# Two transformer layers with latent and differential attention and routed experts

A Trainium2 kernel in raw Bass, and a series of changes to it. Each change is traced through the code, then its result is given.

SP streams weight pieces of 2048 columns from HBM into slots of `raw`: three slots while the attention and dense layers run, then eleven for the experts. The scalar engine copies each piece that is to be split into a high part in `wh`, the vector engine subtracts to get the low part in `wl`, and the tensor engine multiplies with `mm3`, three matmuls per product. In the expert phase a loop over eight experts gathers tokens with a selection matrix, runs 33 pieces, and scatters the result through PSUM banks 5 and 6, from which the vector engine adds into `acc`. A second pass runs when an expert holds more than 128 tokens. The engines are ordered by semaphores with running counts, such as `w_hi`, `w_lo`, `w_used`, `scat_ps` and `acc_done`.

## The inputs

The reference program's inputs, by name, type and shape:

~~~text
x: float32 [1, 256, 1024]
c: float32 [1, 1024]
ctx: float32 [1, 256, 1024]
c_ctx: float32 [1024]
ev_mod_w: float32 [1, 1024, 6144]
ev_mod_b: float32 [1, 6144]
ev_norm_g: float32 [1, 4, 1024]
ev_w_in: float32 [1, 1024, 2240]
ev_conv_w: float32 [1, 3, 512]
ev_q_norm_g: float32 [1, 384]
ev_w_uq: float32 [1, 384, 768]
ev_kv_norm_g: float32 [1, 256]
ev_w_ukv: float32 [1, 256, 1024]
ev_w_out: float32 [1, 1024, 1024]
ev_ffn_gate: float32 [1, 1024, 2816]
ev_ffn_up: float32 [1, 1024, 2816]
ev_ffn_down: float32 [1, 2816, 1024]
od_mod_w: float32 [1, 1024, 6144]
od_mod_b: float32 [1, 6144]
od_norm_g: float32 [1, 4, 1024]
od_w_in: float32 [1, 1024, 2560]
od_lambda: float32 [1, 4, 64]
od_subln_g: float32 [1, 128]
od_w_out: float32 [1, 1024, 1024]
od_router: float32 [1, 1024, 8]
od_exp_gate: float32 [1, 8, 1024, 2816]
od_exp_up: float32 [1, 8, 1024, 2816]
od_exp_down: float32 [1, 8, 2816, 1024]
~~~

## The kernel

This version passes the check below. Parts that the changes do not touch are left out, as marked.

~~~python
import math
from contextlib import ExitStack
import concourse.bass as bass
import numpy as np
from concourse import mybir
ALU = mybir.AluOpType
ACT = mybir.ActivationFunctionType
AX = mybir.AxisListType
F32 = mybir.dt.float32
F32R = mybir.dt.float32r
I32 = mybir.dt.int32
P = 128
D = 1024
KD = D // P
TL = 256
T = 512
FF = 2816
NF = FF // P
NE = 8
EPS = 1e-6
HEADS = 4
QR, KVR = 3, 2
MLA_SCALE = (128 + 64) ** -0.5
DH = 6
DIFF_SCALE = 64 ** -0.5
LAM_INIT = 0.8 - 0.6 * math.exp(-0.3)
PIECE = 2048
P_MOD_A = 0
P_WIN = 8
P_MOD_B = 17
P_MOD_O = 33
P_WOUT = 57
P_MOE = 108
PER_EXPERT = 33
MOE_PIECES = NE * PER_EXPERT
EARLY_SLOTS = 3
SLOTS = 11
SPLITS = 3
AHEAD = SPLITS
S_WIN, S_WOUT, S_GU, S_DOWN, S_OIN, S_OOUT, S_MOE = 0, 9, 13, 35, 46, 56, 60
def piece_of(s):
    return P_WIN + s if s < S_WOUT else P_WOUT + s - S_WOUT
VEC = {}
# ... lines 44 to 48 left out
NVEC = _at
NORMS = [(KD, T), (QR, T), (KVR, T), (KD, T), (KD, T), (KD, T), (KD, T), (KD, TL), (KD, TL), (KD, TL)]
N_E1, N_Q, N_KV, N_EY, N_E2, N_EF, N_O1, N_OY, N_O2, N_OF = range(10)
NDIM = [D, QR * P, KVR * P] + [D] * 7
def chunks_before(n):
    return sum(k for k, _ in NORMS[:n])
RES_BEFORE = {N_E1: 0, N_EY: 0, N_E2: 2 * KD, N_EF: 2 * KD, N_O1: 4 * KD, N_OY: 4 * KD, N_O2: 5 * KD, N_OF: 5 * KD}
def expert_order():
    order = [("gu", 0, 0), ("gu", 0, 1)]
    for g in range(1, 11):
        order += [("gu", g, 0), ("gu", g, 1), ("d", g - 1, 0)]
    return order + [("d", 10, 0)]
ORDER = expert_order()
def build(nc, x_d, vec_d, cst_d, rope_d, dft_d, uq_d, ukv_d, w_d, out_d):
    with ExitStack() as ctx:
        def sb(name, shape, dt=F32):
            return ctx.enter_context(nc.sbuf_tensor(name, shape, dt))
        sems = {}
        def sem(name):
            if name not in sems:
                sems[name] = ctx.enter_context(nc.semaphore(name))
            return sems[name]
        ps = ctx.enter_context(nc.psum_tensor("ps", [P, 8, 512], F32))
# ... lines 72 to 99 left out
        def area(at, *dims):
            n = int(np.prod(dims))
            v = raw[:, H0 + at:H0 + at + n]
            if len(dims) == 2:
                v = v.rearrange("p (a b) -> p a b", a=dims[0])
            if len(dims) == 3:
                v = v.rearrange("p (a b c) -> p a b c", a=dims[0], b=dims[1])
            return v
# ... lines 108 to 141 left out
        yh, yl = (a[:, 6:8, :].rearrange("p a b -> p (a b)") for a in (ah, al))
        acc = x[:, :, TL:T]
        silu_t = lambda g: sq[:, 0, (g % 2) * 256:(g % 2 + 1) * 256]
        hh = lambda g: sq[:, 1, (g % 2) * 256:(g % 2 + 1) * 256]
        def vc(name, a=0, b=None):
            o, w = VEC[name]
            return vec[:, o + a:o + (w if b is None else b)]
        vecs_loaded, x_loaded, even_loaded, odd_loaded = map(sem, ("vecs_loaded", "x_loaded", "even_loaded", "odd_loaded"))
        landed = [sem(f"landed{i}") for i in range(SLOTS)]
# ... lines 151 to 158 left out
        def ordinal(s):
            return s if s < S_DOWN else s - (S_OIN - S_DOWN)
        def evacs(s, who):
            return sum(w == who for w in evac_by[:ordinal(s) + 1])
        def slot_of(i):
            return i % EARLY_SLOTS if i < P_MOE else (i - P_MOE) % SLOTS
        def landings(i):
            return i // EARLY_SLOTS + 1
        early_landings = [P_MOE // EARLY_SLOTS] * EARLY_SLOTS + [0] * (SLOTS - EARLY_SLOTS)
        def slot(n):
            return raw[:, n * PIECE:(n + 1) * PIECE]
        block = ctx.enter_context(nc.Block())
        NK = chunks_before(len(NORMS))
        @block.sync
        def _(sp):
            sp.dma_start(vec[:, :], vec_d).then_inc(vecs_loaded, 16)
            sp.dma_start(x[:, :, :], x_d).then_inc(x_loaded, 16)
            sp.dma_start(cst[:, :, :], cst_d).then_inc(sem("cst_loaded"), 16)
            sp.dma_start(rope[:, :, :], rope_d).then_inc(sem("rope_loaded"), 16)
            sp.dma_start(uq, uq_d).then_inc(sem("uq_loaded"), 16)
            sp.dma_start(ukv, ukv_d).then_inc(sem("ukv_loaded"), 16)
            split_index = {piece_of(s): s for s in range(S_MOE)}
            for i in range(P_MOE):
                if i == piece_of(S_OIN) + 5:
                    sp.wait_ge(sem("y2_used"), 1)
                    sp.dma_start(dftc, dft_d[:, 0:256]).then_inc(sem("dftc_loaded"), 16)
                    sp.dma_start(dftt, dft_d[:, 256:1280].rearrange("p (a b) -> p a b", a=4)).then_inc(sem("dftt_loaded"), 16)
                if i >= EARLY_SLOTS:
                    last = i - EARLY_SLOTS
                    if last in split_index:
                        sp.wait_ge(w_lo, split_index[last] + 1)
                    else:
                        sp.wait_ge(mod_used, last + 1 if last < P_WIN else last + 1 - 9)
                sp.dma_start(slot(slot_of(i)), w_d[i]).then_inc(landed[slot_of(i)], 16)
            for j in range(SLOTS):
                if j < EARLY_SLOTS:
                    sp.wait_ge(w_lo, S_MOE - EARLY_SLOTS + j + 1)
                if j == EARLY_SLOTS:
                    sp.wait_ge(sem("tok_lo"), 2)
                sp.dma_start(slot(j), w_d[P_MOE + j]).then_inc(landed[j], 16)
            with sp.Fori(0, NE - 1) as e:
                for r in range(PER_EXPERT):
                    sp.wait_ge(w_lo, S_MOE + PER_EXPERT * e + r + 1)
                    sp.dma_start(slot(r % SLOTS), w_d[bass.ds(PER_EXPERT * e + (P_MOE + SLOTS + r), 1)].rearrange("o p n -> (o p) n")
                                 ).then_inc(landed[r % SLOTS], 16)
            for j in range(PER_EXPERT * (NE - 1) + SLOTS, MOE_PIECES + AHEAD):
                sp.wait_ge(w_lo, S_MOE + j - SLOTS + 1)
                sp.dma_start(slot(j % SLOTS), w_d[P_MOE + j]).then_inc(landed[j % SLOTS], 16)
            sp.wait_ge(sem("count_ready"), 1)
            most = sp.value_load(cnt[0:1, 0:1], min_val=0, max_val=TL)
            with sp.If(most > P):
                with sp.Fori(0, NE) as e:
                    for r in range(AHEAD, PER_EXPERT + AHEAD):
                        sp.wait_ge(w_lo, S_MOE + MOE_PIECES - SLOTS + r + 1 + PER_EXPERT * e)
                        sp.dma_start(slot(r % SLOTS), w_d[bass.ds(PER_EXPERT * e + (P_MOE + r), 1)].rearrange("o p n -> (o p) n")
                                     ).then_inc(landed[r % SLOTS], 16)
            for k in range(KD):
                sp.wait_ge(res_done, RES_BEFORE[N_OF] + k + 1)
                sp.dma_start(out_d[:, k, :], x[:, k, 0:TL]).then_inc(sem("stored"), 16)
            sp.wait_ge(sem("stored"), 16 * KD)
        @block.scalar
        def _(act):
            chain = [0]
            def link(ins):
                chain[0] += 1
                ins.then_inc(sem("act_chain"), 1)
                act.wait_ge(sem("act_chain"), chain[0])
            done = [0]
            def split(upto):
                while done[0] <= min(upto, S_MOE - 1):
                    s = done[0]
                    i = piece_of(s)
                    act.wait_ge(landed[slot_of(i)], 16 * landings(i))
                    if s >= SPLITS:
                        act.wait_ge(w_used, s - SPLITS + 1)
                    act.activation(wh[:, s % SPLITS, :], slot(slot_of(i)), ACT.Copy).then_inc(w_hi, 1)
                    done[0] += 1
            def squares(n, src, ready=None):
                K, W = NORMS[n]
# ... lines 238 to 244 left out
            def root(n):
                K, W = NORMS[n]
                act.wait_ge(ssq_done, chunks_before(n) + K)
                if n:
                    act.wait_ge(t_ready, chunks_before(n))
                act.activation(rinv[:, 0:W], ps[:, 4, 0:W], ACT.Sqrt, bias=eps[:, 0:1], scale=1.0 / NDIM[n]).then_inc(root_ready, 1)
            def modulate(n, m, layer, which, shift, dst=None):
                K, W = NORMS[n]
                modv = (mod0, mod1)[layer]
                for k in range(K):
                    j = chunks_before(n) + k
                    act.wait_ge(t_ready, j + 1)
                    b = tmp[j % 2] if dst is None else dst(k)
                    for c in range(W // TL):
                        act.activation(b[:, c * TL:(c + 1) * TL], b[:, c * TL:(c + 1) * TL], ACT.Identity,
                                       bias=modv[:, shift + k, c:c + 1],
                                       scale=scl[:, layer, which, k, c:c + 1]).then_inc(mod_h, 1)
                    if dst is None:
                        act.wait_ge(mod_h, 2 * (KD * m + k + 1))
                        act.activation(ah[:, k, 0:W], b[:, 0:W], ACT.Copy).then_inc(mod_hi, 1)
# ... lines 265 to 301 left out
            def attention(name, units, exp, out):
                s_ = lambda k: sem(f"{name}_{k}")
                for i in range(len(units) + 2):
                    if i < len(units):
                        act.wait_ge(s_("negmax"), i + 1)
                        if i >= 2:
                            act.wait_ge(s_("turned"), i - 1)
                        exp(i).then_inc(s_("exp"), 1)
                    if 1 <= i <= len(units):
                        u = i - 1
                        n = units[u][2]
# ... lines 313 to 321 left out
            def exp_e(i):
                n = units[i][2]
                return act.activation(pr_e[:, i % 2, 0:n], ps[:, i % 2, 0:n], ACT.Exp, bias=small[:, 16 + i:17 + i],
                                      scale=MLA_SCALE, accum_out=small[:, 32 + i:33 + i])
            def out_e(u):
                h, j, _, _ = units[u]
                act.activation(ah[:, HEADS + h, j * P:(j + 1) * P], ps[:, 4 + u % 2, 0:P], ACT.Copy
                               ).then_inc(sem("mla_ohi"), 1)
# ... lines 330 to 350 left out
            def hidden_hi(f):
                if f >= 2:
                    if f % 2 == 0:
                        act.wait_ge(sem("f_used"), f // 2)
                    else:
                        act.wait_ge(w_used, S_DOWN + (f - 1) // 2)
                act.wait_ge(evac_dve, evacs(S_GU + f, "dve"))
                act.activation(sh[:, f % 2, :], hid[:, f, :], ACT.Copy).then_inc(sem("hid_hi"), 1)
# ... lines 359 to 399 left out
            def exp_o(i):
                for m in range(2):
                    ins = act.activation(pr_o[:, i % 2, m, :], ps[:, 2 * (i % 2) + m, :], ACT.Exp,
                                         bias=small[:, 16 + 2 * i + m:17 + 2 * i + m], scale=DIFF_SCALE,
                                         accum_out=small[:, 40 + 2 * i + m:41 + 2 * i + m])
                return ins
            def out_o(u):
                h, j, _, _ = ounits[u]
                act.activation(o_o[:, h, j * P:(j + 1) * P], ps[:, 6 + u % 2, 0:P], ACT.Copy).then_inc(sem("diff_out"), 1)
            attention("diff", ounits, exp_o, out_o)
            act.wait_ge(sem("diff_out"), len(ounits))
            act.activation(o_sq[:, :, :].rearrange("p a b -> p (a b)"), o_o[:, :, :].rearrange("p a b -> p (a b)"),
                           ACT.Square).then_inc(sem("osq_ready"), 1)
# ... lines 413 to 437 left out
            def gathered(idx):
                act.wait_ge(sem("xh_ps"), idx)
                act.activation(xeh[:, :, :].rearrange("p a b -> p (a b)"),
                               ps[:, 5:7, :].rearrange("p a b -> p (a b)"), ACT.Copy).then_inc(sem("xe_h"), 1)
            def experts(ps_no):
                base, gb, ab = S_MOE + MOE_PIECES * ps_no, 88 * ps_no, 9 * ps_no
                def split_q(e, q):
                    n = q % SLOTS
                    act.wait_ge(landed[n], 3 * 16 * e + 16 * (early_landings[n] + 24 * ps_no + q // SLOTS + 1))
                    act.wait_ge(w_used, PER_EXPERT * e + base + q - SPLITS + 1)
                    act.activation(wh[:, q % SPLITS, :], slot(n), ACT.Copy).then_inc(w_hi, 1)
                if ps_no == 0:
                    for q in range(AHEAD):
                        split_q(0, q)
                gathered(ab + 1)
                with act.Fori(0, NE) as e:
                    for q, (kind, g, half) in enumerate(ORDER):
# ... lines 455 to 464 left out
                        turned = {3: 0, 4: 1}.get(q, g + 1 if kind == "d" and 1 <= g <= 9 else None)
                        if turned is not None:
                            act.wait_ge(sem("hid_T"), 11 * e + (gb + turned + 1))
                            act.activation(sh[:, turned % 2, 0:256], ps[:, 4, 0:256], ACT.Copy).then_inc(sem("hT_hi"), 1)
                        if q == 4:
                            act.wait_ge(sem("selT_ps"), e + (8 * ps_no + 1))
                            act.activation(selT, ps[:, 7, 0:TL], ACT.Copy)
                            act.activation(gslot, ps[:, 7, TL:TL + 1], ACT.Copy).then_inc(sem("selT_ready"), 1)
                        if q == 31:
                            gathered(e + (ab + 2))
            experts(0)
            act.wait_ge(sem("count_ready"), 1)
            most = act.value_load(cnt[0:1, 0:1], min_val=0, max_val=TL)
            with act.If(most > P):
                experts(1)
            squares(N_OF, lambda k: acc[:, k, :], lambda k: act.wait_ge(sem("acc_final"), 1))
            root(N_OF)
        @block.vector
        def _(dve):
            chain = [0]
            def link(ins):
                chain[0] += 1
                ins.then_inc(sem("dve_chain"), 1)
                dve.wait_ge(sem("dve_chain"), chain[0])
            done = [0]
            def split(upto):
                while done[0] <= min(upto, S_MOE - 1):
                    s = done[0]
                    dve.wait_ge(w_hi, s + 1)
                    dve.tensor_tensor(wl[:, s % SPLITS, :], slot(slot_of(piece_of(s))), wh[:, s % SPLITS, :].bitcast(F32),
                                      ALU.subtract).then_inc(w_lo, 1)
                    done[0] += 1
            def inverse(n):
                W = NORMS[n][1]
                dve.wait_ge(root_ready, n + 1)
                dve.reciprocal(rinv[:, 0:W], rinv[:, 0:W]).then_inc(rinv_ready, 1)
                dve.wait_ge(rinv_ready, n + 1)
            def normed(n, src, dst, k):
                dve.tensor_tensor(dst, src, rinv[:, 0:NORMS[n][1]], ALU.mult).then_inc(t_ready, 1)
            def modulate(n, m, dst=None):
                K, W = NORMS[n]
                inverse(n)
                dve.wait_ge(res_done, RES_BEFORE[n])
                for k in range(K + 1):
                    if k < K:
                        j = chunks_before(n) + k
                        if k >= 2 and dst is None:
                            dve.wait_ge(mod_lo, KD * m + k - 1)
                        normed(n, x[:, k, 0:W], tmp[j % 2] if dst is None else dst(k), k)
                    if k and dst is None:
                        j = chunks_before(n) + k - 1
                        dve.wait_ge(mod_hi, KD * m + k)
                        dve.tensor_tensor(al[:, k - 1, 0:W], tmp[j % 2][:, 0:W], ah[:, k - 1, 0:W].bitcast(F32),
                                          ALU.subtract).then_inc(mod_lo, 1)
            def residual(n, src, layer, which):
                K, W = NORMS[n]
# ... lines 521 to 535 left out
            def flat(v):
                return v.rearrange("p a b -> p (a b)")
            def take_modulation(layer, lo, hi, bank):
                modv = (mod0, mod1)[layer]
                link(dve.tensor_tensor(flat(modv[:, lo:hi, :]), ps[:, bank, 2 * lo:2 * hi],
                                       vc(f"mod_b{layer}", 2 * lo, 2 * hi), ALU.add))
            def scale_pre(layer, which, chunk):
                modv = (mod0, mod1)[layer]
                return dve.scalar_tensor_tensor(out=flat(scl[:, layer, which, :, :]), in0=flat(modv[:, chunk:chunk + KD, :]),
                                                scalar=1.0, in1=vc(f"norm{layer}", 16 * which, 16 * which + 16),
                                                op0=ALU.add, op1=ALU.mult)
            def scale_post(layer, which, chunk):
                modv = (mod0, mod1)[layer]
                return dve.tensor_tensor(flat(scl[:, layer, which, :, :]), flat(modv[:, chunk:chunk + KD, :]),
                                         vc(f"norm{layer}", 16 * which, 16 * which + 16), ALU.mult)
# ... lines 551 to 594 left out
            def conv_lo(c):
                dve.wait_ge(sem("conv_hi"), c + 1)
                dve.tensor_tensor(al[:, c, :], tmp[c % 2], ah[:, c, :].bitcast(F32), ALU.subtract).then_inc(sem("conv_lo"), 1)
# ... lines 598 to 615 left out
            def rotate(dst, turned, w, signal, buf, heads):
                t = tmp[buf][0:w, 0:heads * TL].rearrange("p (h t) -> p h t", h=heads)
                for h in range(heads):
                    dve.tensor_tensor(t[:, h, :], turned[:, h, :], sinb[0:w, :], ALU.mult)
                    ins = dve.tensor_tensor(dst[:, h, :], dst[:, h, :], cosb[0:w, :], ALU.mult)
                link(ins)
                dve.tensor_tensor(dst, dst, t, ALU.add).then_inc(signal, 1)
# ... lines 623 to 629 left out
            def attention(name, units, scale, scaled, out):
                s_ = lambda k: sem(f"{name}_{k}")
                nm = 1 if name == "mla" else 2
                sums = 32 if name == "mla" else 40
                for i in range(len(units) + 2):
                    if i < len(units):
                        n = units[i][2]
                        dve.wait_ge(s_("scores"), i + 1)
# ... lines 638 to 644 left out
                    if i >= 2:
                        out(i - 2)
                    if i < len(units):
                        dve.wait_ge(s_("exp"), i + 1)
                        cols = slice(sums + nm * i, sums + nm * (i + 1))
# ... lines 650 to 652 left out
            def scaled_e(i):
                n = units[i][2]
                return dve.tensor_scalar(pr_e[:, i % 2, 0:n], pr_e[:, i % 2, 0:n], small[:, 32 + i:33 + i], None, ALU.mult)
            def out_e(u):
                h, j, _, _ = units[u]
                cols = slice(j * P, (j + 1) * P)
                dve.wait_ge(sem("mla_ohi"), u + 1)
                dve.tensor_tensor(al[:, HEADS + h, cols], ps[:, 4 + u % 2, 0:P], ah[:, HEADS + h, cols].bitcast(F32),
                                  ALU.subtract).then_inc(sem("mla_out"), 1)
# ... lines 662 to 676 left out
            def hidden_lo(f):
                dve.wait_ge(sem("hid_hi"), f + 1)
                dve.tensor_tensor(sl[:, f % 2, :], hid[:, f, :], sh[:, f % 2, :].bitcast(F32), ALU.subtract
                                  ).then_inc(sem("hid_lo"), 1)
# ... lines 681 to 705 left out
            def scaled_o(i):
                at = 40 + 2 * i
                link(dve.tensor_scalar(small[:, at + 1:at + 2], small[:, at + 1:at + 2], small[:, 7:8], None, ALU.mult))
                link(dve.tensor_scalar(pr_o[:, i % 2, 0, :], pr_o[:, i % 2, 0, :], small[:, at:at + 1], None, ALU.mult))
                return dve.scalar_tensor_tensor(out=pr_o[:, i % 2, 0, :], in0=pr_o[:, i % 2, 1, :],
                                                scalar=small[:, at + 1:at + 2], in1=pr_o[:, i % 2, 0, :],
                                                op0=ALU.mult, op1=ALU.add)
# ... lines 713 to 726 left out
            def two(at):
                return small[:, at:at + 2]
            def eight(at):
                return small[:, at:at + 16].rearrange("p (t e) -> p t e", t=2)
# ... lines 731 to 749 left out
            link(dve.scalar_tensor_tensor(out=flat(L), in0=flat(oh), scalar=-3.0e38, in1=flat(L), op0=ALU.mult, op1=ALU.add))
            pick(L, v2, oh2)
            dve.tensor_tensor(small[:, 2:4], v2, v1, ALU.subtract).then_inc(sem("top_diff"), 1)
            dve.wait_ge(sem("top_exp"), 1)
            link(dve.tensor_scalar(v1, small[:, 4:6], 1.0, None, ALU.add))
            link(dve.reciprocal(v1, v1))
            link(dve.tensor_tensor(v2, small[:, 4:6], v1, ALU.mult))
            for t in range(2):
                ins = dve.tensor_scalar(gates[:, t, :], oh[:, t, :], v1[:, t:t + 1], None, ALU.mult)
            link(ins)
            for t in range(2):
                ins = dve.scalar_tensor_tensor(out=gates[:, t, :], in0=oh2[:, t, :], scalar=v2[:, t:t + 1],
                                               in1=gates[:, t, :], op0=ALU.mult, op1=ALU.add)
            link(ins)
            dve.tensor_tensor(flat(oh), flat(oh), flat(oh2), ALU.add).then_inc(sem("mask_ready"), 1)
            link(dve.memset(flat(rg[:, :, :]), -1.0))
            for t in range(2):
                ins = dve.tensor_copy(rg[:, 0:NE, 2 + t], gates[:, t, :])
            dve.wait_ge(sem("rank_ps"), 1)
            link(dve.scalar_tensor_tensor(out=flat(t_), in0=ps[:, 4, 16:32], scalar=1.0, in1=flat(oh), op0=ALU.add, op1=ALU.mult))
            for t in range(2):
                ins = dve.tensor_scalar(rg[:, 0:NE, t], t_[:, t, :], -1.0, None, ALU.add)
            link(ins)
            dve.tensor_reduce(cnt[:, :], ps[:, 4, 32:40], AX.X, ALU.max).then_inc(sem("count_ready"), 1)
            for t in range(2):
                dve.wait_ge(sem("tok_hi"), t + 1)
                dve.tensor_tensor(h2l[:, t, :], ps[:, 2 * t:2 * t + 2, :].rearrange("p a b -> p (a b)"),
                                  h2h[:, t, :].bitcast(F32), ALU.subtract).then_inc(sem("tok_lo"), 1)
            dve.memset(acc, 0.0).then_inc(sem("acc_done"), 1)
            def select(e):
                link_in_loop(dve.tensor_copy(cur, rg[:, bass.ds(e, 1), :].rearrange("p o c -> p (o c)")))
                for t in range(2):
                    ins = dve.tensor_scalar(sel[:, t, :], iota, cur[:, t:t + 1], None, ALU.is_equal)
                ins.then_inc(sem("sel_ready"), 1)
            cur_count = [None]
            def link_in_loop(ins):
                ins.then_inc(sem("cur_ready"), 1)
                dve.wait_ge(sem("cur_ready"), cur_count[0])
            def gathered(idx):
                dve.wait_ge(sem("xl_ps"), idx)
                dve.tensor_copy(flat(xel[:, :, :]), ps[:, 0:2, :].rearrange("p a b -> p (a b)")).then_inc(sem("xe_l"), 1)
            def experts(ps_no):
                base, gb, ab = S_MOE + MOE_PIECES * ps_no, 88 * ps_no, 9 * ps_no
                def split_q(e, q):
                    dve.wait_ge(w_hi, PER_EXPERT * e + (base + q + 1))
                    dve.tensor_tensor(wl[:, q % SPLITS, :], slot(q % SLOTS), wh[:, q % SPLITS, :].bitcast(F32),
                                      ALU.subtract).then_inc(w_lo, 1)
                cur_count[0] = ab + 1
                select(0)
                if ps_no == 0:
                    for q in range(AHEAD):
                        split_q(0, q)
                gathered(ab + 1)
                with dve.Fori(0, NE) as e:
                    for q, (kind, g, half) in enumerate(ORDER):
                        if kind == "gu" and half == 1:
                            dve.wait_ge(sem("moe_silu"), 11 * e + (gb + g + 1))
                            gu = ps[:, g % 2, :].rearrange("p (b w c) -> p b w c", b=2, w=2)
                            dve.tensor_tensor(hh(g).rearrange("p (b c) -> p b c", b=2),
                                              silu_t(g).rearrange("p (b c) -> p b c", b=2), gu[:, :, 1, :],
                                              ALU.mult).then_inc(sem("moe_hid"), 1)
                        if q == 32:
                            dve.wait_ge(sem("y_h"), e + (8 * ps_no + 1))
                            dve.scalar_tensor_tensor(out=yl, in0=ps[:, 2:4, :].rearrange("p a b -> p (a b)"),
                                                     scalar=gslot, in1=yh.bitcast(F32), op0=ALU.mult,
                                                     op1=ALU.subtract).then_inc(sem("y_l"), 1)
                        split_q(e, q + AHEAD)
                        turned = {3: 0, 4: 1}.get(q, g + 1 if kind == "d" and 1 <= g <= 9 else None)
                        if turned is not None:
                            dve.wait_ge(sem("hT_hi"), 11 * e + (gb + turned + 1))
                            dve.tensor_tensor(sl[:, turned % 2, 0:256], ps[:, 4, 0:256],
                                              sh[:, turned % 2, 0:256].bitcast(F32), ALU.subtract).then_inc(sem("hT_lo"), 1)
                        if q == 28:
                            dve.wait_ge(sem("selT_ps"), e + (8 * ps_no + 1))
                            cur_count[0] = e + (ab + 2)
                            select(e + 1)
                        if q == 31:
                            gathered(e + (ab + 2))
                    for c in range(4):
                        dve.wait_ge(sem("scat_ps"), 4 * e + (32 * ps_no + c + 1))
                        dve.tensor_tensor(acc[:, 2 * c:2 * c + 2, :], acc[:, 2 * c:2 * c + 2, :],
                                          ps[:, 5 + c % 2, :].rearrange("p (a b) -> p a b", a=2), ALU.add
                                          ).then_inc(sem("acc_done"), 1)
            experts(0)
            dve.wait_ge(sem("count_ready"), 1)
# ... lines 835 to 839 left out
            dve.memset(small[:, 0:1], 0.0).then_inc(sem("acc_final"), 1)
            residual(N_OF, lambda k: acc[:, k, :], 1, 3)
        @block.tensor
        def _(pe):
            def mm3(out, lh, ll, rh, rl, start, stop):
                pe.matmul(out, lh, rh, start=start, stop=False)
                pe.matmul(out, lh, rl, start=False, stop=False)
                return pe.matmul(out, ll, rh, start=False, stop=stop)
            def sum_squares(n):
                K, W = NORMS[n]
# ... lines 850 to 856 left out
            def modulation(i, bank, m0):
                n = slot_of(i)
                pe.wait_ge(landed[n], 16 * landings(i))
                for c in range(2):
                    for k in range(KD):
                        mm = pe.matmul(ps[:, bank, 2 * (m0 + c):2 * (m0 + c) + 2],
                                       slot(n)[:, k * 256 + c * P:k * 256 + (c + 1) * P], condS[:, k, :],
                                       start=(k == 0), stop=(k == KD - 1))
                mm.then_inc(mod_used, 1)
            def piece(s, W, first=None, widths=(P, P), tokens=False):
                pe.wait_ge(w_lo, s + 1)
                c0 = ordinal(s)
                if c0 >= 2:
                    last = s - 2 if s not in (S_OIN, S_OIN + 1) else s - 2 - (S_OIN - S_DOWN)
                    if evacs(last, "act"):
                        pe.wait_ge(evac_act, evacs(last, "act"))
# ... lines 873 to 922 left out
            for n, (w, parts) in enumerate(jobs):
# ... lines 924 to 927 left out
                for k, (l, r) in enumerate(parts):
                    mm = pe.matmul(ps[0:w, n % 4, :], l, r, start=(k == 0), stop=(k == len(parts) - 1))
                mm.then_inc(sem("proj_ps"), 1)
                if n == 11:
# ... lines 932 to 935 left out
            def attention(name, units, scores, pv, pr, filler):
                s_ = lambda k: sem(f"{name}_{k}")
                tb, ob = (2, 4) if name == "mla" else (4, 6)
                pt = pt_e if name == "mla" else pt_o
                for i in range(len(units) + 2):
                    if i < len(units):
                        if i >= 2:
                            pe.wait_ge(s_("exp"), i - 1)
                        scores(i).then_inc(s_("scores"), 1)
                    filler(i)
                    if 1 <= i <= len(units):
                        u = i - 1
                        pe.wait_ge(s_("probs"), u + 1)
                        if u >= 2:
                            pe.wait_ge(s_("pt"), u - 1)
                        for b in range(units[u][2] // P):
                            mm = pe.transpose(ps[:, tb + u % 2, b * P:(b + 1) * P], pr(u, b), ident)
                        mm.then_inc(s_("turned"), 1)
                    if i >= 2:
                        u = i - 2
                        pe.wait_ge(s_("pt"), u + 1)
                        if u >= 2:
                            pe.wait_ge(s_("out"), u - 1)
                        nb = units[u][2] // P
                        for b in range(nb):
                            mm = pe.matmul(ps[:, ob + u % 2, 0:P], pv(u, b), pt[:, u % 2, b * P:(b + 1) * P],
                                           start=(b == 0), stop=(b == nb - 1))
                        mm.then_inc(s_("pv"), 1)
            units = mla_units()
            pe.wait_ge(sem("proj_ready"), len(jobs))
            pe.wait_ge(sem("rope_done"), 3)
            def scores_e(i):
                h, j, n, k0 = units[i]
                pe.matmul(ps[:, i % 2, 0:n], q_nope[:, h, j * P:(j + 1) * P], k_nope[:, h, k0:k0 + n], start=True, stop=False)
                return pe.matmul(ps[:, i % 2, 0:n], q_pe[0:64, h, j * P:(j + 1) * P], k_pe[0:64, k0:k0 + n],
                                 start=False, stop=True)
            def filler_e(i):
                first, last = (24 * i) // (len(units) + 2), (24 * (i + 1)) // (len(units) + 2)
                for n in range(first, last):
                    modulation(P_MOD_O + n, 6, 2 * n)
            attention("mla", units, scores_e,
                      lambda u, b: v_e[:, units[u][3] // P + b, units[u][0] * P:(units[u][0] + 1) * P],
                      lambda u, b: pr_e[:, u % 2, b * P:(b + 1) * P], filler_e)
            pe.wait_ge(sem("mla_out"), len(units))
            pe.wait_ge(sem("mla_pt"), len(units))
            for p in range(4):
                piece(S_WOUT + p, T)
            sum_squares(N_EY)
            sum_squares(N_E2)
            for m in range(NF):
                piece(S_GU + m, T, (lambda k: pe.wait_ge(mod_lo, KD + k + 1)) if m == 0 else None)
            pe.wait_ge(evac_dve, evacs(S_GU + NF - 1, "dve"))
            for f in range(NF):
                s = S_DOWN + f // 2
                if f % 2 == 0:
                    pe.wait_ge(w_lo, s + 1)
                pe.wait_ge(sem("hid_lo"), f + 1)
                for m in range(KD):
                    at = (f % 2) * D + m * P
                    mm = mm3(ps[:, m, :], wh[:, s % SPLITS, at:at + P], wl[:, s % SPLITS, at:at + P],
                             sh[:, f % 2, :], sl[:, f % 2, :], f == 0, f == NF - 1)
                mm.then_inc(w_used if f % 2 else sem("f_used"), 1)
            pe.wait_ge(sem("y2_act"), 2)
            pe.wait_ge(sem("y2_dve"), 2)
            sum_squares(N_EF)
            sum_squares(N_O1)
            def turn(p):
                src = q_o[:, 2 * p:2 * p + 2, :] if p < 3 else k_o[:, 2 * p - 6:2 * p - 4, 0:TL]
                pe.wait_ge(evac_act, evacs(S_OIN + p, "act"))
                if p >= 2:
                    pe.wait_ge(sem("orope_done"), p - 1)
                else:
                    pe.wait_ge(root_ready, N_O1 + 1)
                pe.matmul(ps[:, 4 + (p + 1) % 2, :], rot, src, start=True, stop=True).then_inc(sem("orope_ps"), 1)
            for p in range(10):
                W = T if 3 <= p < 6 else TL
# ... lines 1012 to 1031 left out
            def scores_o(i):
                h, j, n, _ = ounits[i]
                for m in range(2):
                    mm = pe.matmul(ps[:, 2 * (i % 2) + m, :], q_o[64 * m:64 * m + 64, h, j * P:(j + 1) * P],
                                   k_o[64 * m:64 * m + 64, h, :], start=True, stop=True)
                return mm
# ... lines 1038 to 1042 left out
            pe.wait_ge(sem("o_lo"), DH)
            for p in range(4):
                piece(S_OOUT + p, TL)
            sum_squares(N_OY)
            sum_squares(N_O2)
            pe.wait_ge(mod_h, 3 * 2 * KD + KD)
            pe.wait_ge(root_ready, N_O2 + 1)
            router = vc("router").rearrange("p (k e) -> p k e", k=KD)
            for t in range(2):
                for k in range(KD):
                    mm = pe.matmul(ps[:, 4, 8 * t:8 * t + 8], h2f[:, k, t * P:(t + 1) * P], router[:, k, :],
                                   start=(k == 0), stop=(k == KD - 1))
            mm.then_inc(sem("logits_ps"), 1)
            for t in range(2):
                for k in range(KD):
                    mm = pe.transpose(ps[:, 2 * t + k // 4, (k % 4) * P:(k % 4 + 1) * P], h2f[:, k, t * P:(t + 1) * P], ident)
                mm.then_inc(sem("tok_ps"), 1)
            pe.wait_ge(sem("mask_ready"), 1)
            mask = [small[:, 32 + 8 * t:40 + 8 * t] for t in range(2)]
            pe.matmul(ps[:, 4, 16:24], tri, mask[0], start=True, stop=True)
            pe.matmul(ps[:, 4, 24:32], ones, mask[0], start=True, stop=False)
            pe.matmul(ps[:, 4, 24:32], tri, mask[1], start=False, stop=True)
            pe.matmul(ps[:, 4, 32:40], ones, mask[0], start=True, stop=False)
            pe.matmul(ps[:, 4, 32:40], ones, mask[1], start=False, stop=True).then_inc(sem("rank_ps"), 1)
            pe.wait_ge(sem("tok_lo"), 2)
            pe.wait_ge(sem("count_ready"), 1)
            def gather(idx, added):
                pe.wait_ge(sem("sel_ready"), idx)
                pe.wait_ge(sem("acc_done"), added)
                for src, bank, done in ((h2h, 5, "xh_ps"), (h2l, 0, "xl_ps")):
                    for k in range(KD):
                        for t in range(2):
                            mm = pe.matmul(ps[:, bank + k // 4, (k % 4) * P:(k % 4 + 1) * P],
                                           src[:, t, k * P:(k + 1) * P], sel[:, t, :], start=(t == 0), stop=(t == 1))
                    mm.then_inc(sem(done), 1)
            def experts(ps_no):
                base, gb, ab = S_MOE + MOE_PIECES * ps_no, 88 * ps_no, 9 * ps_no
                def turn_hidden(e, g):
                    pe.wait_ge(sem("moe_hid"), 11 * e + (gb + g + 1))
                    for b in range(2):
                        mm = pe.transpose(ps[:, 4, b * P:(b + 1) * P], hh(g)[:, b * P:(b + 1) * P], ident)
                    mm.then_inc(sem("hid_T"), 1)
                gather(ab + 1, 32 * ps_no + 1)
                with pe.Fori(0, NE) as e:
                    for q, (kind, g, half) in enumerate(ORDER):
                        b = q % SPLITS
                        if q == 0:
                            pe.wait_ge(sem("xe_h"), e + (ab + 1))
                            pe.wait_ge(sem("xe_l"), e + (ab + 1))
                        if q == 32:
                            gather(e + (ab + 2), 4 * e + (32 * ps_no + 1))
                        pe.wait_ge(w_lo, PER_EXPERT * e + (base + q + 1))
                        if kind == "gu":
                            for k in range(4):
                                kk = 4 * half + k
                                mm = mm3(ps[:, g % 2, :], xeh[:, kk, :], xel[:, kk, :], wh[:, b, k * 512:(k + 1) * 512],
                                         wl[:, b, k * 512:(k + 1) * 512], kk == 0, kk == KD - 1)
                        else:
                            pe.wait_ge(sem("hT_lo"), 11 * e + (gb + g + 1))
                            for f in range(2):
                                for c in range(2):
                                    at = f * D + c * 512
                                    mm = mm3(ps[:, 2 + c, :], sh[:, g % 2, f * P:(f + 1) * P], sl[:, g % 2, f * P:(f + 1) * P],
                                             wh[:, b, at:at + 512], wl[:, b, at:at + 512],
                                             g == 0 and f == 0, g == 10 and f == 1)
                        mm.then_inc(w_used, 1)
                        if q == 3:
                            turn_hidden(e, 0)
                            for t in range(2):
                                pe.transpose(ps[:, 7, t * P:(t + 1) * P], sel[:, t, :].bitcast(F32), ident)
                            pe.matmul(ps[:, 7, TL:TL + 1], sel[:, 0, :].bitcast(F32), cur[:, 2:3], start=True, stop=False)
                            pe.matmul(ps[:, 7, TL:TL + 1], sel[:, 1, :].bitcast(F32), cur[:, 3:4], start=False, stop=True
                                      ).then_inc(sem("selT_ps"), 1)
                        if kind == "d" and g <= 9:
                            turn_hidden(e, g + 1)
                    pe.wait_ge(sem("selT_ready"), e + (8 * ps_no + 1))
                    pe.wait_ge(sem("y_l"), e + (8 * ps_no + 1))
                    pe.wait_ge(sem("xe_h"), e + (ab + 2))
                    for c in range(4):
                        if c >= 2:
                            pe.wait_ge(sem("acc_done"), 4 * e + (32 * ps_no + c))
                        for k in (2 * c, 2 * c + 1):
                            out = ps[:, 5 + c % 2, (k % 2) * TL:(k % 2 + 1) * TL]
                            pe.matmul(out, yh[:, k * P:(k + 1) * P], selT, start=True, stop=False)
                            mm = pe.matmul(out, yl[:, k * P:(k + 1) * P], selT, start=False, stop=True)
                        mm.then_inc(sem("scat_ps"), 1)
            experts(0)
            most = pe.value_load(cnt[0:1, 0:1], min_val=0, max_val=TL)
            with pe.If(most > P):
                experts(1)
            sum_squares(N_OF)
def mla_units():
    return [(h, j, T if j < 2 else TL, 0 if j < 2 else TL) for h in range(HEADS) for j in range(4)]
def diff_units():
    return [(h, j, T, 0) for h in range(DH) for j in range(2)]
def _chunked(w):
    return w.reshape(-1, P, w.shape[-1]).transpose(1, 0, 2)
def _columns(w):
    n = w.shape[1] // 256
    return w.reshape(KD, P, n, 256).transpose(2, 1, 0, 3).reshape(n, P, PIECE)
def _rows(w):
    n = w.shape[0] // 256
    return w.reshape(n, 2, P, D).transpose(0, 2, 1, 3).reshape(n, P, PIECE)
def _constants():
    cst = np.zeros((P, 5, P), np.float32)
    r = np.arange(P)
    cst[r, 0, r] = 1.0
    cst[:, 1, :] = 1.0
    cst[:, 2, :] = r[:, None] < r[None, :]
# ... lines 1152 to 1174 left out
def kernel(x, c, ctx, c_ctx, ev_mod_w, ev_mod_b, ev_norm_g, ev_w_in, ev_conv_w, ev_q_norm_g, ev_w_uq,
# ... lines 1176 to 1179 left out
    A = np.asarray
# ... lines 1181 to 1205 left out
    for part in (_columns(A(ev_w_out)[0]), _columns(np.concatenate([g, u], 2).reshape(D, 2 * FF)), _rows(A(ev_ffn_down)[0]),
                 _columns(A(od_w_in)[0]), _columns(A(od_w_out)[0])):
        stream[at:at + len(part)] = part
        at += len(part)
    gate, up, down = A(od_exp_gate)[0], A(od_exp_up)[0], A(od_exp_down)[0]
    gu_at = [q for q, o in enumerate(ORDER) if o[0] == "gu"]
# ... lines 1212 to 1223 left out
    aps = [nc.dram_tensor(n, v.shape, mybir.dt.from_np(v.dtype), kind="ExternalInput").ap() for n, v in arrays.items()]
    out = nc.dram_tensor("out", (P, KD, TL), F32, kind="ExternalOutput").ap()
# ... lines 1226 to 1229 left out
~~~

## The check

Each version is built for the chip and then run in the instruction-level simulator with its race detector on. The run must end, and the outputs must be finite and agree with the reference within bounds. A version can fail by a data race (a PSUM bank conflict among them), a semaphore race, a deadlock, NaN or inf, wrong values, a read of memory that it has not written, or a refusal by the build. The simulator fills memory that was never written with NaN and refuses most reads of bytes that still belong to an earlier tile.

## Change 1, to the kernel above

~~~diff
--- before.py
+++ after.py
@@ -775,7 +775,7 @@
                 dve.wait_ge(sem("tok_hi"), t + 1)
                 dve.tensor_tensor(h2l[:, t, :], ps[:, 2 * t:2 * t + 2, :].rearrange("p a b -> p (a b)"),
                                   h2h[:, t, :].bitcast(F32), ALU.subtract).then_inc(sem("tok_lo"), 1)
-            dve.memset(acc, 0.0).then_inc(sem("acc_done"), 1)
+            dve.memset(acc, 0.0).then_inc(sem("area_free"), 1)
             def select(e):
                 link_in_loop(dve.tensor_copy(cur, rg[:, bass.ds(e, 1), :].rearrange("p o c -> p (o c)")))
                 for t in range(2):
@@ -1068,7 +1068,8 @@
             pe.wait_ge(sem("count_ready"), 1)
             def gather(idx, added):
                 pe.wait_ge(sem("sel_ready"), idx)
-                pe.wait_ge(sem("acc_done"), added)
+                if added is not None:
+                    pe.wait_ge(sem("acc_done"), added)
                 for src, bank, done in ((h2h, 5, "xh_ps"), (h2l, 0, "xl_ps")):
                     for k in range(KD):
                         for t in range(2):
@@ -1090,7 +1091,7 @@
                             pe.wait_ge(sem("xe_h"), e + (ab + 1))
                             pe.wait_ge(sem("xe_l"), e + (ab + 1))
                         if q == 32:
-                            gather(e + (ab + 2), 4 * e + (32 * ps_no + 1))
+                            gather(e + (ab + 2), 4 * e + 32 * ps_no)
                         pe.wait_ge(w_lo, PER_EXPERT * e + (base + q + 1))
                         if kind == "gu":
                             for k in range(4):
~~~

The change moves the increment on the `acc` memset from `acc_done` to `area_free`, lets `gather` skip its `acc_done` wait when `added` is `None`, and lowers the `q == 32` threshold by one. Two things are to be checked: whether the `c >= 2` scatter waits ask for counts of `acc_done` that the adds supply, and whether the first `gather`'s threshold, `32 * ps_no + 1`, is reachable.

`acc_done` is now raised by the adds into `acc`, four per expert, each behind `dve.wait_ge(sem("scat_ps"), 4 * e + (32 * ps_no + c + 1))`. For expert 0 the scatter waits ask for 2 adds at `c` = 2 and 3 at `c` = 3. By then the tensor engine has raised `scat_ps` to 2 and 3, so those adds can run.

In pass 0 the first gather is `gather(1, 1)`. `added` is 1, not `None`, so the wait stays. In the kernel above the memset and add 0 make exactly the 2 that `c` = 2 awaits before bank 5 is rewritten, so that first unit was the memset's alone. It now goes to `area_free`, and `acc_done` stands at 0.

The tensor engine therefore stops before the matmuls that raise `xh_ps` and `xl_ps`. The scalar engine waits in `gathered` for `xh_ps` at 1. The vector engine waits there for `xl_ps` at 1, ahead of the loop that holds the adds. The gather needs an add and every add needs the gather. Pass 1's `gather(10, 33)` exceeds the 32 adds too, but pass 0 stops first.

Verdict: it deadlocks.

Result: the version deadlocked.

~~~text
DeadlockException: Deadlock detected!
simulate(): machine quiescent with 42 timeline(s) still parked — deadlock:
  core 0 I-10281: parked on SemWait { wait: SyncWait { sync_type: semaphore, id: 96, ant_name: Some("barrier_Pool_Activation_PE_DVE_SP_gather"), wait_mode: sem_ge_imm, wait_value: Some(4), wait_reg: None }, receive_overhead_ns: 8 }
  core 0 I-10287: parked on SemWait { wait: SyncWait { sync_type: semaphore, id: 117, ant_name: Some("w_lo"), wait_mode: sem_ge_reg, wait_value: None, wait_reg: Some("SP_tmp_326") }, receive_overhead_ns: 0 }
  core 0 I-2035: parked on SemWait { wait: SyncWait { sync_type: semaphore, id: 180, ant_name: Some("xh_ps"), wait_mode: sem_ge_imm, wait_value: Some(1), wait_reg: None }, receive_overhead_ns: 8 }
[cut]
~~~

## Change 2, to the kernel above

~~~diff
--- before.py
+++ after.py
@@ -194,7 +194,7 @@
                 if j < EARLY_SLOTS:
                     sp.wait_ge(w_lo, S_MOE - EARLY_SLOTS + j + 1)
                 if j == EARLY_SLOTS:
-                    sp.wait_ge(sem("tok_lo"), 2)
+                    sp.wait_ge(sem("area_free"), 1)
                 sp.dma_start(slot(j), w_d[P_MOE + j]).then_inc(landed[j], 16)
             with sp.Fori(0, NE - 1) as e:
                 for r in range(PER_EXPERT):
@@ -775,7 +775,7 @@
                 dve.wait_ge(sem("tok_hi"), t + 1)
                 dve.tensor_tensor(h2l[:, t, :], ps[:, 2 * t:2 * t + 2, :].rearrange("p a b -> p (a b)"),
                                   h2h[:, t, :].bitcast(F32), ALU.subtract).then_inc(sem("tok_lo"), 1)
-            dve.memset(acc, 0.0).then_inc(sem("acc_done"), 1)
+            dve.memset(acc, 0.0).then_inc(sem("area_free"), 1)
             def select(e):
                 link_in_loop(dve.tensor_copy(cur, rg[:, bass.ds(e, 1), :].rearrange("p o c -> p (o c)")))
                 for t in range(2):
@@ -970,6 +970,8 @@
                 return pe.matmul(ps[:, i % 2, 0:n], q_pe[0:64, h, j * P:(j + 1) * P], k_pe[0:64, k0:k0 + n],
                                  start=False, stop=True)
             def filler_e(i):
+                for n in range(i, 24, len(units) + 2):
+                    pass
                 first, last = (24 * i) // (len(units) + 2), (24 * (i + 1)) // (len(units) + 2)
                 for n in range(first, last):
                     modulation(P_MOD_O + n, 6, 2 * n)
@@ -1068,7 +1070,8 @@
             pe.wait_ge(sem("count_ready"), 1)
             def gather(idx, added):
                 pe.wait_ge(sem("sel_ready"), idx)
-                pe.wait_ge(sem("acc_done"), added)
+                if added is not None:
+                    pe.wait_ge(sem("acc_done"), added)
                 for src, bank, done in ((h2h, 5, "xh_ps"), (h2l, 0, "xl_ps")):
                     for k in range(KD):
                         for t in range(2):
@@ -1079,10 +1082,14 @@
                 base, gb, ab = S_MOE + MOE_PIECES * ps_no, 88 * ps_no, 9 * ps_no
                 def turn_hidden(e, g):
                     pe.wait_ge(sem("moe_hid"), 11 * e + (gb + g + 1))
+                    if g or ps_no:
+                        pe.wait_ge(sem("hT_lo"), 11 * e + (gb + g))
+                    else:
+                        pe.wait_ge(sem("hT_lo"), 11 * e)
                     for b in range(2):
                         mm = pe.transpose(ps[:, 4, b * P:(b + 1) * P], hh(g)[:, b * P:(b + 1) * P], ident)
                     mm.then_inc(sem("hid_T"), 1)
-                gather(ab + 1, 32 * ps_no + 1)
+                gather(ab + 1, 32 * ps_no if ps_no else None)
                 with pe.Fori(0, NE) as e:
                     for q, (kind, g, half) in enumerate(ORDER):
                         b = q % SPLITS
@@ -1090,7 +1097,7 @@
                             pe.wait_ge(sem("xe_h"), e + (ab + 1))
                             pe.wait_ge(sem("xe_l"), e + (ab + 1))
                         if q == 32:
-                            gather(e + (ab + 2), 4 * e + (32 * ps_no + 1))
+                            gather(e + (ab + 2), 4 * e + 32 * ps_no)
                         pe.wait_ge(w_lo, PER_EXPERT * e + (base + q + 1))
                         if kind == "gu":
                             for k in range(4):
@@ -1120,7 +1127,7 @@
                     pe.wait_ge(sem("xe_h"), e + (ab + 2))
                     for c in range(4):
                         if c >= 2:
-                            pe.wait_ge(sem("acc_done"), 4 * e + (32 * ps_no + c))
+                            pe.wait_ge(sem("acc_done"), 4 * e + (32 * ps_no + c - 1))
                         for k in (2 * c, 2 * c + 1):
                             out = ps[:, 5 + c % 2, (k % 2) * TL:(k % 2 + 1) * TL]
                             pe.matmul(out, yh[:, k * P:(k + 1) * P], selT, start=True, stop=False)
~~~

The change signals the `acc` memset on `area_free`, has SP's slot refill wait on it, renumbers the `acc_done` waits accordingly, and adds an `hT_lo` wait in `turn_hidden`. Two things are to be checked: whether each lowered `acc_done` threshold still covers the last read of the PSUM bank written next, and whether `area_free` reaching 1 implies that all earlier users of the slots' bytes have finished.

`acc_done` now counts only adds: four per expert, 32 per pass. Before `c` = 2 rewrites bank 5, the threshold `4 * e + (32 * ps_no + 1)` includes add 0, that bank's reader; `c` = 3 asks for one more, add 1, the reader of bank 6. The `q == 32` gather awaits all four adds of the previous expert, and pass 1's first gather awaits all 32 of pass 0. Pass 0's first gather precedes every add, and the memset it used to await touches no PSUM. The new `hT_lo` wait, `11 * e + (gb + g)`, repeats a count that the preceding `d` piece already awaited, or 0 at the very start.

The memset stands directly behind the second `h2l` subtraction, whose increment takes `tok_lo` to 2, the value SP awaits in the kernel above. The Trainium skill's PSUM page states that VectorE's queue is strict FIFO, so `area_free` at 1 comes behind both subtractions and every wait before them. The vector engine reaches the memset before `experts(0)`, so SP's wait ends without any of the DMAs behind it.

Verdict: it passes the check.

Result: the version passed the check.

## Change 3, on top of change 2

~~~diff
--- before.py
+++ after.py
@@ -1127,7 +1127,7 @@
                     pe.wait_ge(sem("xe_h"), e + (ab + 2))
                     for c in range(4):
                         if c >= 2:
-                            pe.wait_ge(sem("acc_done"), 4 * e + (32 * ps_no + c - 1))
+                            pe.wait_ge(sem("acc_done"), 4 * e + (32 * ps_no + c))
                         for k in (2 * c, 2 * c + 1):
                             out = ps[:, 5 + c % 2, (k % 2) * TL:(k % 2 + 1) * TL]
                             pe.matmul(out, yh[:, k * P:(k + 1) * P], selT, start=True, stop=False)
~~~

The change raises by one the `acc_done` count that the tensor engine awaits before its third and fourth scatter groups of each expert. Two things are to be checked: whether the vector engine can reach that count from the `scat_ps` increments already made, and whether the count guarantees that bank `5 + c % 2` has been read by the add from two groups before.

In the version it starts from, `acc_done` is raised by the adds into `acc`, four per expert and 32 per pass, so `4 * e + 32 * ps_no` of them precede an expert's scatter. At `c` = 2 the new count asks for two more, adds 0 and 1. Add 1 awaits `scat_ps` at `4 * e + (32 * ps_no + 2)`, which group 1 raises before the tensor engine stops. At `c` = 3 it asks for adds 0 to 2, and add 2 awaits the increment of group 2, already issued. No awaited add depends on the group being held. The largest threshold, at `e` = 7, `ps_no` = 1 and `c` = 3, is 63 of 64 adds.

Group 2 writes bank 5, which add 0 reads; group 3 writes bank 6, which add 1 reads. The vector engine issues the adds in the order of `c`, each with one increment. Two adds of this expert therefore include add 0, and three include add 1. Each count covers the reader of the bank plus one further add, so the bank has been read before the matmuls overwrite it.

Verdict: it passes the check.

Result: the version passed the check.

## Change 4, on top of change 2

~~~diff
--- before.py
+++ after.py
@@ -194,7 +194,7 @@
                 if j < EARLY_SLOTS:
                     sp.wait_ge(w_lo, S_MOE - EARLY_SLOTS + j + 1)
                 if j == EARLY_SLOTS:
-                    sp.wait_ge(sem("area_free"), 1)
+                    sp.wait_ge(sem("tok_lo"), 2)
                 sp.dma_start(slot(j), w_d[P_MOE + j]).then_inc(landed[j], 16)
             with sp.Fori(0, NE - 1) as e:
                 for r in range(PER_EXPERT):
~~~

The change makes SP wait for `tok_lo` to reach 2, instead of `area_free` to reach 1, before it fills slot `EARLY_SLOTS` and those after it. Two things are to be checked: whether `tok_lo` at 2 implies that every earlier access to those slots' bytes has finished, and whether the memset of `acc` stays ordered against other accesses of `acc` with no engine waiting on `area_free`.

The second `tok_lo` increment is on the `h2l` subtraction with `t` = 1, and the next vector instruction is the memset that raises `area_free`. No wait and no other instruction stands between them. So `area_free` at 1 covered what `tok_lo` at 2 covers, plus the memset's own write. That write goes to `acc`, which collects adds through all eight experts while slots 0 to 10 are refilled, so its bytes are not slot bytes. Every access to the slots that the version it starts from orders before these DMAs stays ordered.

A wait on `area_free` could order only work behind the memset. The adds run on the same vector queue. Between the memset and the loop that holds the adds stand `select(0)`, with its wait on `cur_ready`, three splits and the copy in `gathered`; the Trainium skill's VectorE page says one intervening instruction or a semaphore removes the stale same-engine read. The scalar engine's `squares(N_OF, ...)` reads `acc` behind `acc_final`, raised after `experts(0)`. Earlier accesses are held by waits in front of the memset, which are unchanged.

Verdict: it passes the check.

Result: the version passed the check.
